# A change to a kernel

A Trainium2 kernel in raw Bass. Each change is traced through the code before it is run; then its result is given, and at the end why.

## The inputs

From the reference program:

~~~python
D_MODEL = 1024
BATCH = 1
SEQ = 256
DEPTH = 1
CTX_LEN = 256
GRID_W = 64
D_MIX = D_MODEL
ATTN_WIDTH = D_MIX // 2
SSM_WIDTH = D_MIX - ATTN_WIDTH
HEAD_DIM = 64
N_Q_HEADS = ATTN_WIDTH // HEAD_DIM
N_KV_HEADS = N_Q_HEADS // 4
KV_WIDTH = N_KV_HEADS * HEAD_DIM
Q_BLOCK = 128
ATTN_SCALE = HEAD_DIM ** -0.5
ROPE_THETA = 10000.0
ROPE_HALF = HEAD_DIM // 2
ROPE_FREQS = ROPE_HALF // 2
SSM_GROUP = 16
N_SSM_GROUPS = SSM_WIDTH // SSM_GROUP
SSM_STATE = 64
N_DIRS = 2
NORM_EPS = 1e-6
Q_END = ATTN_WIDTH
K_END = Q_END + KV_WIDTH
V_END = K_END + KV_WIDTH
GA_END = V_END + ATTN_WIDTH
U_END = GA_END + SSM_WIDTH
IN_WIDTH = U_END + SSM_WIDTH
kernel_name = 'hymba_gqa_s5_diffusion_layer'
~~~

The reference program's inputs, by name, type and shape:

~~~text
x: float32 [1, 256, 1024]
c: float32 [1, 1024]
ctx: float32 [1, 256, 1024]
c_ctx: float32 [1024]
w_ada: float32 [1, 1024, 3072]
b_ada: float32 [1, 3072]
pre_norm: float32 [1, 1024]
post_norm: float32 [1, 1024]
w_in: float32 [1, 1024, 2304]
q_norm: float32 [1, 64]
k_norm: float32 [1, 64]
ssm_lam_re: float32 [1, 2, 32, 64]
ssm_lam_im: float32 [1, 2, 32, 64]
ssm_log_dt: float32 [1, 2, 32]
ssm_b_re: float32 [1, 2, 32, 64, 16]
ssm_b_im: float32 [1, 2, 32, 64, 16]
ssm_c_re: float32 [1, 2, 32, 16, 64]
ssm_c_im: float32 [1, 2, 32, 16, 64]
ssm_d: float32 [1, 32, 16]
w_glu: float32 [1, 512, 512]
b_glu: float32 [1, 512]
w_out: float32 [1, 1024, 1024]
~~~

## The kernel

This version passes the check below. Parts that the changes do not touch are left out, as marked.

~~~python
from contextlib import ExitStack
import concourse.bass as bass
from concourse import mybir
ALU = mybir.AluOpType
ACT = mybir.ActivationFunctionType
F32 = mybir.dt.float32
AX_X = mybir.AxisListType.X
P = 128
D = 1024
KT = D // P
S_LAT = 256
S_CTX = 256
TOK = S_CTX + S_LAT
HD = 64
NH = 8
NKV = 2
KEYT = TOK // P
EPS = 1e-6
G = 32
SP_ = 16
L = 8
NC = S_LAT // L
TAPS = L + 1
SEG = 4
NJ = NC // SEG
ROW = 2 * SEG * 2 * G
GW = G * SP_
SSM_N = 64
Q0, KV0, GA0, U0, GS0 = 0, 512, 768, 1280, 1792
BW = 256
BLK = KT * BW
SLOTS = 5
STREAM = ([("ada", b) for b in (0, 4, 1, 5, 2, 6, 3, 7)]
          + [("u", 0), ("u", 1), ("kv", 0), ("q", 0), ("q", 1), ("ga", 0), ("ga", 1), ("gs", 0), ("gs", 1)]
          + [("ada", 8), ("ada", 9), ("ada", 10), ("ada", 11)]
          + [("T", 0), ("T", 1), ("glu", 0), ("x", 0)]
          + [("out", b) for b in range(4)])
PLACE = {key: n for n, key in enumerate(STREAM)}
def last_reader(n):
    kind, b = STREAM[n]
    if kind == "ada":
        return ("ada", n) if n < 8 else ("gate", b - 8)
    return {"u": ("u", 4 * b + 3), "kv": ("kv", 3), "q": ("q", b), "ga": ("ga", 2 * b + 1),
            "gs": ("gs", 2 * b + 1), "T": ("y", 1), "glu": ("glu", 3)}[kind]
USES = {}
RESULTS = {}
def _results():
    USES.clear()
    RESULTS.clear()
    def put(key, bank):
        USES[bank] = USES.get(bank, 0) + 1
        RESULTS[key] = (bank, USES[bank])
    for b in range(8):
        put(("ada", b), b % 2)
        put(("mT", b), (4, 7)[b % 2])
    for k in range(KT):
        put(("xT", k), 2 + k % 2)
    for n in range(8):
        put(("u", n), n % 2)
        put(("phi", n, 0), 5)
        put(("phi", n, 1), 6)
    for n in range(8):
        put(("UT", n), 2 + n % 2)
    for n in range(8):
        put(("S", n), (4, 7)[n % 2])
    for n in range(4):
        put(("kv", n), n % 2)
    for n in range(2):
        put(("q", n), 5 + n)
    put(("M", 0), 4)
    put(("M", 1), 7)
    put(("M0", 0), 2)
    for n in range(4):
        put(("ga", n), n % 2)
    put(("kT", 0), 3)
    put(("qT", 0), 2)
    put(("qT", 1), 7)
    for n in range(2 * NH):
        put(("sc", n), 4 + n % 3)
        put(("pt", n), 2 + n % 2)
    for n in range(NH // 2):
        put(("o", n), 7)
    for kind, count in (("gs", 4), ("gate", 4), ("gb", 2), ("y", 2), ("yT", 2)):
        for n in range(count):
            put((kind, n), n % 2)
    for n in range(4):
        put(("glu", n), (0, 1, 6, 7)[n])
    for n in range(4):
        put(("out", n), (4, 5, 2, 3)[n])
_results()
BESIDE = [[("gs", 0)], [("gs", 1)], [("gs", 2)], [("gs", 3)], [("gate", n) for n in range(4)],
          [("gb", 0), ("gb", 1)], [("y", 0)], [("y", 1)], [], []]
TWO_PI = 6.283185307179586
PI32 = 3.1415925
INV_2PI = 1.0 / TWO_PI
ROUND = 12582912.0
C1 = 6.28125
C2 = 0.0019350051879882812
C3 = TWO_PI - C1 - C2
MISC = 2
FIRST = {"cc": 2 * KT, "bias": 2 * KT, "pre": KT, "lam": 3 * G}
TABLES = {"quad": P, "id16": SP_, "d": 8, "bglu": 4, "rope": 4 * HD}
def bcast(ap, at, n):
    dims = [list(d) for d in ap.ap]
    dims.insert(at, [0, n])
    return bass.AP(ap.tensor, ap.offset, dims)
def columns(ap, widths):
    views, at = {}, 0
    for name, width in widths.items():
        views[name] = ap[:, at:at + width]
        at += width
    return views
def hymba_layer(nc, x, first_in, ctx_in, w_ada, b_ada_g, post, w_in, qk_norm, bc_in, w_glu, w_out,
                ident_in, tables_in, out):
    kernel_scratch = nc.dram_tensor("toeplitz_rows", [G, SP_, (2 * L - 1) * SP_], F32, kind="Internal")
    rows = kernel_scratch.ap()
    with ExitStack() as stack:
        def sb(name, *shape):
            return stack.enter_context(nc.sbuf_tensor(name, [P, *shape], F32))
        def sem(name):
            return stack.enter_context(nc.semaphore(name))
        ps = stack.enter_context(nc.psum_tensor("ps", [P, 8, 512], F32))
# ... lines 123 to 127 left out
        U = sb("U", G, 2 * NC)
        early = sb("early", 4096)
        qT_mem = sb("qT_mem", NH * S_LAT)
        kT = sb("kT", TOK)
        V = sb("V", KEYT, NKV * HD)
# ... lines 133 to 141 left out
        silu_c = sb("silu_c", KT, 32)
        ssq = sb("ssq", 40)
        rstd = sb("rstd", 40)
        mhalf = sb("mhalf", 32)
        red = sb("red", 8, 2, 2)
        mshift = sb("mshift", KT, 2)
        mgain = sb("mgain", KT, 2)
        nmax = sb("nmax", 2 * NH)
        rsum = sb("rsum", 2 * NH)
        rinv = sb("rinv", 2 * NH)
        first = sb("first", sum(FIRST.values()))
        ccb, bias_ada, pre, lam = columns(first, FIRST).values()
        ccb = ccb.rearrange("p (v k) -> p v k", v=2)
        lam = lam.rearrange("p (i g) -> p i g", i=3)
        tables = sb("tables", sum(TABLES.values()))
        quad, id16, dcol, bglu, ropes = columns(tables, TABLES).values()
        ropes = ropes.rearrange("p (t r d) -> p t r d", t=2, r=2)
        hT = hT_mem[:, :].rearrange("p (k t) -> p k t", k=KT)
        phi = phi_mem[:, :].rearrange("p (g r n) -> p g r n", g=G, r=2)
        S = scan_mem[:, :].rearrange("p (j b s r g) -> p j b s r g", j=NJ, b=2, s=SEG, r=2)
        phiT = scan_mem[:, 0:2048].rearrange("p (b g r t q) -> p b g r t q", b=2, g=4, r=2, t=L)
        vt = scan_mem[:, 2048:4096].rearrange("p (i n) -> p i n", i=4)
        xc = early[:, :].rearrange("p (i d) -> p i d", i=4)
        u_sb = early[:, 0:2048].rearrange("p (g t q) -> p g t q", g=G, t=4)
        neg_c = bc_mem[:, 0:2, :]
        b_blk = early[:, 2048:4096].rearrange("p (r g n) -> p r g n", r=2, g=G)
        raw = early[:, 0:1280].rearrange("p (t n) -> p t n", t=2)
        rot_a = early[:, 1280:1920]
        prob = early[:, 0:2048].rearrange("p (i n) -> p i n", i=4)
        ga = early[:, 2048:3072].rearrange("p (i t) -> p i t", i=4)
        gs = early[:, 3072:4096].rearrange("p (i t) -> p i t", i=4)
        m_ada = V[:, :, :].rearrange("p a b -> p (a b)")[:, 0:512].rearrange("p (b n) -> p b n", b=2)
        w8 = pw
        qT = qT_mem[:, :].rearrange("p (h t) -> p h t", h=NH)
        merged = phi_mem[:, 0:2048].rearrange("p (k t) -> p k t", k=KT)
        hprev = phi_mem[:, 2048:4096].rearrange("p (c r g) -> p c r g", c=NC, r=2)
        PT = phi_mem[:, 4096:8192].rearrange("p (b h k t) -> p b h k t", b=2, h=2, k=KEYT)
        pool_t = pool_mem[:, 0:1024].rearrange("p (i n) -> p i n", i=2)
        m_rows = pool_mem[:, :].rearrange("p (g n) -> p g n", g=8)
        gate_m = bc_mem[:, 0:2, :].rearrange("p a b -> p (a b)")
        post_b = bc_mem[:, 2:4, :].rearrange("p a b -> p (a b)")
        y_sb = hT_mem[:, 0:1024].rearrange("p (t g q) -> p t g q", g=8, t=L)
        yT = hT_mem[:, 1024:2048].rearrange("p (j t c) -> p j t c", j=4, t=L)
        gpost = hT_mem[:, 2048:3072]
        sig = hT_mem[:, 3072:4096].rearrange("p (i t c) -> p i t c", i=4, t=L)
        e_phi = kT[:, :].rearrange("p (t r g) -> p t r g", t=L, r=2)
        prod = bc_mem[:, 0:2, :].rearrange("p c (a g) -> p (c a) g", g=G)
        qsum = kT[:, :].rearrange("p (a g) -> p a g", g=G)
        brow = scan_mem[:, 2048:3072]
        rot_b = scan_mem[:, 3072:3712]
        o_sb = scan_mem[:, 0:2048].rearrange("p (i d) -> p i d", i=2)
        a4 = sb("a4", 4, G)
        a64 = sb("a64", 4, G)
        carry = small[:, 0:4 * SEG - 4, :].rearrange("p (m r) g -> p m r g", r=2)
        skip = sb("skip", 8, SP_)
        sq_junk = sb("sq_junk", HD)
        sq_out = early[:, 0:512]
        slot_loaded = [sem(f"slot_loaded{s}") for s in range(SLOTS)]
        bank_filled = [sem(f"bank_filled{b}") for b in range(8)]
        bank_drained = [sem(f"bank_drained{b}") for b in range(8)]
        first_loaded = sem("first_loaded")
        ident_loaded = sem("ident_loaded")
        xc_loaded = [sem(f"xc_loaded{i}") for i in range(4)]
        bc_loaded = sem("bc_loaded")
        misc_loaded = sem("misc_loaded")
        post_loaded = sem("post_loaded")
        brow_loaded = sem("brow_loaded")
        silu_zeroed = sem("silu_zeroed")
        silu_ready = sem("silu_ready")
        dt_ready = sem("dt_ready")
        damp_ready = sem("damp_ready")
        mag_ready = sem("mag_ready")
        angle_ready = sem("angle_ready")
        trig_ready = sem("trig_ready")
        ssx_ready = sem("ssx_ready")
        rstdx_ready = sem("rstdx_ready")
        xn_ready = sem("xn_ready")
        h_ready = sem("h_ready")
        phiT_ready = sem("phiT_ready")
        epsi_ready = sem("epsi_ready")
        bh_ready = sem("bh_ready")
        pool_consts = sem("pool_consts")
        psi_ready = sem("psi_ready")
        bblk_ready = sem("bblk_ready")
        skip_ready = sem("skip_ready")
        rows_written = sem("rows_written")
        ssqk_ready = sem("ssqk_ready")
        rstdqk_ready = sem("rstdqk_ready")
        w8_ready = sem("w8_ready")
        scan_step = sem("scan_step")
        carry_step = sem("carry_step")
# ... lines 233 to 239 left out
        sig_ready = sem("sig_ready")
        sso_ready = sem("sso_ready")
        sso_sum = sem("sso_sum")
        rstdo_ready = sem("rstdo_ready")
        o_ready = sem("o_ready")
        out_written = sem("out_written")
        dve_step = sem("dve_step")
        act_step = sem("act_step")
        pool_step = sem("pool_step")
        def filled(eng, key):
            bank, use = RESULTS[key]
            eng.wait_ge(bank_filled[bank], use)
            return bank
        def drained(eng, key):
            bank, use = RESULTS[key]
            eng.wait_ge(bank_drained[bank], use)
        def block_of(key):
            return ring[:, PLACE[key] % SLOTS, :]
        def loaded(eng, key):
            n = PLACE[key]
            eng.wait_ge(slot_loaded[n % SLOTS], LOADS[key])
        LOADS = {}
        per_slot = [0] * SLOTS
        for n, key in enumerate(STREAM):
            per_slot[n % SLOTS] += 16 * (L if key[0] == "T" else 1)
            LOADS[key] = per_slot[n % SLOTS]
        block = stack.enter_context(nc.Block())
        @block.sync
        def _(sp):
            def cols(w, c0):
                return w.rearrange("(k p) n -> p k n", p=P)[:, :, c0:c0 + BW]
            sources = {"ada": (w_ada, 0), "u": (w_in, U0), "kv": (w_in, KV0), "q": (w_in, Q0),
                       "ga": (w_in, GA0), "gs": (w_in, GS0), "out": (w_out, 0)}
            sp.dma_start(first[:, :], first_in).then_inc(first_loaded, 16)
            sp.dma_start(ident[:, :], ident_in).then_inc(ident_loaded, 16)
            for i in range(4):
                src = (ctx_in, x)[i // 2]
                sp.dma_start(xc[:, i, :], src[(i % 2) * P:(i % 2 + 1) * P, :]).then_inc(xc_loaded[i], 16)
            for n, key in enumerate(STREAM):
                kind, b = key
                if n == 2:
                    sp.dma_start(bc_mem[:, :, :], bc_in).then_inc(bc_loaded, 16)
                if n >= SLOTS:
                    filled(sp, last_reader(n - SLOTS))
                dst = ring[:, n % SLOTS, :]
                done = slot_loaded[n % SLOTS]
                if kind in sources:
                    w, c0 = sources[kind]
                    sp.dma_start(dst.rearrange("p (k n) -> p k n", k=KT), cols(w, c0 + b * BW)).then_inc(done, 16)
                elif kind == "glu":
                    sp.dma_start(dst.rearrange("p (k n) -> p k n", k=4),
                                 w_glu.rearrange("(k p) n -> p k n", p=P)).then_inc(done, 16)
                elif kind == "x":
                    sp.dma_start(dst.rearrange("p (k n) -> p k n", k=2),
                                 x.rearrange("(k p) n -> p k n", p=P)).then_inc(done, 16)
                else:
                    if b == 0:
                        sp.wait_ge(rows_written, 16 * 12)
                    for t in range(L):
                        src = rows.rearrange("g q n -> q g n")[:, b * 16:b * 16 + 16, (L - 1 - t) * SP_:(2 * L - 1 - t) * SP_]
                        sp.dma_start(dst.rearrange("p (g n) -> p g n", g=16)[t * SP_:(t + 1) * SP_],
                                     src).then_inc(done, 16)
            for t in range(2):
                sp.wait_ge(o_ready, 2 * (t + 1))
                sp.dma_start(out[t * P:(t + 1) * P, :], o_sb[:, t, :]).then_inc(out_written, 16)
            sp.wait_ge(out_written, 32)
        @block.gpsimd
        def _(pool):
            steps = [0]
            def step(ins):
                steps[0] += 1
                ins.then_inc(pool_step, 1)
                return steps[0]
            pool.memset(silu_c[:, :, :], 0.0).then_inc(silu_zeroed, 1)
            pool.memset(mhalf[:, :], -0.5).then_inc(pool_consts, 1)
            pool.memset(bh[:, :, GW:GW + SP_], 0.0).then_inc(pool_consts, 1)
            pool.memset(pw[:, 0, 0, :], 1.0).then_inc(pool_consts, 1)
            pool.memset(pw[:, 0, 1, :], 0.0).then_inc(pool_consts, 1)
            pool.memset(qT[:, :, :], 0.0).then_inc(qT_zeroed, 1)
            def rsqrt(n0, n1, ready, count):
                s = step(pool.tensor_scalar(rstd[:, n0:n1], ssq[:, n0:n1], 1.0 / count, EPS, ALU.mult, ALU.add))
                pool.wait_ge(pool_step, s)
                pool.tensor_tensor(rstd[:, n0:n1], rstd[:, n0:n1], mhalf[:, 0:n1 - n0], ALU.pow).then_inc(ready, 1)
            pool.wait_ge(pool_consts, 4)
            for half in range(2):
                pool.wait_ge(ssx_ready, 2 * half + 2)
                rsqrt(2 * half, 2 * half + 2, rstdx_ready, D)
            pool.wait_ge(bc_loaded, 16)
            pool.wait_ge(epsi_ready, 2)
            pool.wait_ge(bh_ready, 1)
            s = step(pool.tensor_scalar(neg_c[:, :, :], bc_mem[:, 2:4, :], -1.0, 0.0, ALU.mult, ALU.add))
            pool.wait_ge(pool_step, s)
            def cmat(ap, g0):
                return bcast(ap[:, g0 * SP_:(g0 + 4) * SP_].rearrange("p (g q) -> p g q", g=4), 2, L)
            def power(r, g0):
                return bcast(e_psi[:, :, r, g0:g0 + 4].rearrange("p t g -> p g t"), 3, SP_)
            def spread_b():
                filled(pool, ("xT", KT - 1))
                s = step(pool.memset(b_blk[:, :, :, :], 0.0))
                pool.wait_ge(pool_step, s)
                for r in range(2):
                    for d in range(2):
                        pool.tensor_copy(b_blk[d * 64:(d + 1) * 64, r, :, d * SP_:(d + 1) * SP_],
                                         bh[d * 64:(d + 1) * 64, r, 0:GW].rearrange("p (g q) -> p g q", g=G))\
                            .then_inc(bblk_ready, 1)
                        pool.wait_ge(bblk_ready, 2 * r + d + 1)
            added = [0, 0]
            for g0 in range(0, G, 4):
# ... lines 348 to 357 left out
                for r in range(2):
                    pool.wait_ge(pool_step, made[r])
                    added[r] = step(pool.tensor_tensor(out_[r], out_[r], tmp[r], ALU.add))
            step(pool.tensor_copy(psi[:, 0, :, 0, :], bc_mem[:, 2, :].rearrange("p (g q) -> p g q", g=G)))
            pool.wait_ge(pool_step, steps[0])
# ... lines 363 to 370 left out
            for key in (("M", 0), ("M", 1), ("M0", 0)):
                drained(pool, key)
            for j in range(4):
                for p0, c0, c1, r0 in ((0, 0, SP_, L - 1), (0, SP_, L * SP_, L), (SP_, 2 * SP_, TAPS * SP_, 0)):
                    dst = rows.rearrange("g q n -> q g n")[:, j * 8:j * 8 + 8, r0 * SP_:r0 * SP_ + c1 - c0]
                    pool.dma_start(dst, m_rows[32 * j + p0:32 * j + p0 + SP_, :, c0:c1]).then_inc(rows_written, 16)
            pool.wait_ge(hprev_ready, 8)
            pool.dma_start(brow[0:1, :], b_ada_g).then_inc(brow_loaded, 16)
            for t in range(2):
                pool.wait_ge(sso_sum, t + 1)
                rsqrt(36 + t, 37 + t, rstdo_ready, D)
        @block.scalar
        def _(act):
            def load(dst, src, s):
                act.dma_start(dst, src).then_inc(s, 16)
            load(tables[:, :], tables_in, misc_loaded)
            load(gains[:, :, :], bass.AP(qk_norm.tensor, qk_norm.offset, [[0, P], [HD, 2], [1, HD]]), misc_loaded)
# ... lines 388 to 395 left out
            for i in range(4):
                act.wait_ge(xc_loaded[i], 16)
                if i:
                    act.wait_ge(ssx_ready, i)
                act.activation(phi_mem[:, 0:1024], xc[:, i, :], ACT.Square, accum_out=ssq[:, i:i + 1]).then_inc(ssx_ready, 1)
            def copy_xT(k):
                bank = filled(act, ("xT", k))
                act.activation(hT[:, k, :], ps[:, bank, :], ACT.Copy).then_inc(bank_drained[bank], 1)
            def copy_ada(b):
                bank = filled(act, ("ada", b))
                if b >= 2:
                    filled(act, ("mT", b - 2))
                act.activation(m_ada[:, b % 2, :], ps[:, bank, 0:BW], ACT.Copy).then_inc(bank_drained[bank], 1)
            def copy_phi(n):
                for h in range(2):
                    bank = filled(act, ("phi", n, h))
                    act.activation(phi[:, 4 * n + 2 * h:4 * n + 2 * h + 2, :, :].rearrange("p g r n -> p (g r n)"),
                                   ps[:, bank, :], ACT.Copy).then_inc(bank_drained[bank], 1)
# ... lines 414 to 444 left out
            def act_chain(ins):
                chain[0] += 1
                ins.then_inc(act_step, 1)
                act.wait_ge(act_step, chain[0])
            for n in range(4):
                bank = filled(act, ("kv", n))
                dst = kc_raw[:, n, :] if n < 2 else raw[:, n - 2, 512:640]
                act_chain(act.activation(dst, ps[:, bank, 0:P], ACT.Copy))
                act.activation(V[:, n, :], ps[:, bank, P:2 * P], ACT.Copy).then_inc(bank_drained[bank], 1)
            for t in range(2):
                bank = filled(act, ("q", t))
                act.activation(raw[:, t, 0:512], ps[:, bank, :], ACT.Copy).then_inc(bank_drained[bank], 1)
            for t in range(2):
                drained(act, ("q", t))
                for h in range(10):
                    act_chain(act.activation(sq_junk[:, :], raw[:, t, h * HD:(h + 1) * HD], ACT.Square,
                                             accum_out=ssq[:, 4 + 10 * t + h:5 + 10 * t + h]))
                act.activation(sq_junk[:, :], kc_raw[:, t, 0:HD], ACT.Square,
                               accum_out=ssq[:, 24 + 2 * t:25 + 2 * t]).then_inc(ssqk_ready, 1)
                act.wait_ge(ssqk_ready, 2 * t + 1)
                act.activation(sq_junk[:, :], kc_raw[:, t, HD:2 * HD], ACT.Square,
                               accum_out=ssq[:, 25 + 2 * t:26 + 2 * t]).then_inc(ssqk_ready, 1)
                act.wait_ge(ssqk_ready, 2 * t + 2)
            for h in range(2):
# ... lines 469 to 477 left out
            for t in range(2):
                bank = filled(act, ("qT", t))
                for half in range(2):
                    rows_ = slice(64 * half, 64 * half + 64)
                    ins = act.activation(qT[rows_, 4 * half:4 * half + 4, t * P:(t + 1) * P],
# ... lines 483 to 487 left out
            def copy_pt(n):
                bank = filled(act, ("pt", n))
                h, t = n // 2, n % 2
                if h >= 4:
                    act.wait_ge(bank_filled[7], RESULTS[("o", h // 2 - 2)][1])
                act.activation(PT[:, (h // 2) % 2, h % 2, :, t * P:(t + 1) * P],
                               ps[:, bank, :].rearrange("p (k t) -> p k t", k=KEYT), ACT.Copy).then_inc(bank_drained[bank], 1)
# ... lines 495 to 530 left out
            for n in range(4):
                bank = filled(act, ("out", n))
                if n:
                    act.wait_ge(sso_ready, n)
                act.activation(sq_out[:, :], ps[:, bank, :], ACT.Square, accum_out=ssq[:, 28 + n:29 + n]).then_inc(sso_ready, 1)
        @block.vector
        def _(dve):
            steps = [0]
            def step(ins):
                steps[0] += 1
                ins.then_inc(dve_step, 1)
                return steps[0]
            def settle(s=None):
                dve.wait_ge(dve_step, steps[0] if s is None else s)
# ... lines 545 to 577 left out
            settle()
            ts(sm(9), sm(7), -1.0, TWO_PI / 4, ALU.mult, ALU.add).then_inc(angle_ready, 1)
            step(tt(sm(12), lr, lr, ALU.mult))
            step(tt(sm(13), li, li, ALU.mult))
# ... lines 582 to 604 left out
            for i in range(4):
                dve.wait_ge(rstdx_ready, i // 2 + 1)
                ts(xc[:, i, :], xc[:, i, :], rstd[:, i:i + 1], None, ALU.mult).then_inc(xn_ready, 1)
            dve.wait_ge(pool_consts, 4)
            def double(tab, n):
                m = min(n, tab.shape[1] - 1 - n)
                t4 = [vt[:, i, 0:m * G].rearrange("p (e g) -> p e g", g=G) for i in range(4)]
                cmul(tab[:, n + 1:n + 1 + m, 0, :], tab[:, n + 1:n + 1 + m, 1, :], tab[:, 1:1 + m, 0, :], tab[:, 1:1 + m, 1, :],
                     bcast(tab[:, n, 0, :], 1, m), bcast(tab[:, n, 1, :], 1, m), t4)
                settle()
# ... lines 615 to 621 left out
            def gq(ap):
                return ap.rearrange("p (g q) -> p g q", g=G)
            def phi_batch(n):
# ... lines 625 to 640 left out
                settle(s2)
                tt(o[:, :, 1], t[2], t[3], ALU.add).then_inc(phiT_ready, 1)
                dve.wait_ge(phiT_ready, 2 * n + 2)
            def ada_reduce(n):
                b = STREAM[n][1]
                bank = filled(dve, ("mT", n))
                dve.tensor_reduce(red[:, b, :, :], ps[:, bank, 0:2 * P].rearrange("p (f j v) -> p f v j", f=2, j=4)[:, :, 0:2, :],
                                  AX_X, ALU.add).then_inc(bank_drained[bank], 1)
            def modulate(pair):
                bank, use = RESULTS[("mT", 2 * pair + 1)]
                dve.wait_ge(bank_drained[bank], use)
                f = slice(2 * pair, 2 * pair + 2)
                step(tt(mshift[:, f, :], red[:, pair, :, :], bcast(bias_ada[:, f], 2, 2), ALU.add))
                step(tt(mgain[:, f, :], red[:, 4 + pair, :, :],
                        bcast(bias_ada[:, 8 + 2 * pair:10 + 2 * pair], 2, 2), ALU.add))
                settle()
                step(stt(mgain[:, f, :], mgain[:, f, :], 1.0, bcast(pre[:, f], 2, 2), ALU.add, ALU.mult))
                settle()
                for k in (2 * pair, 2 * pair + 1):
                    drained(dve, ("xT", k))
                    for v, c0 in ((1, 0), (0, S_CTX)):
                        o = hT[:, k, c0:c0 + 256]
                        ts(o, o, mgain[:, k, v:v + 1], mshift[:, k, v:v + 1], ALU.mult, ALU.add).then_inc(h_ready, 1)
            def discretise_b():
                tmp = [vt[:, i, :].rearrange("p (g q) -> p g q", g=G) for i in range(4)]
                dve.wait_ge(bc_loaded, 16)
                cmul(gq(bh[:, 0, 0:GW]), gq(bh[:, 1, 0:GW]), bcast(sm(20), 2, SP_), bcast(sm(21), 2, SP_),
                     gq(bc_mem[:, 0, :]), gq(bc_mem[:, 1, :]), tmp, last=bh_ready)
                dve.wait_ge(bh_ready, 1)
# ... lines 670 to 680 left out
            def as_matrix(m, re, im):
                step(dve.tensor_copy(m[:, 0, :], re))
                step(dve.tensor_copy(m[:, 2, :], im))
                step(ts(m[:, 1, :], im, -1.0, None, ALU.mult))
                settle()
# ... lines 686 to 692 left out
            for n in range(8):
                drained(dve, ("S", n))
            dve.wait_ge(psi_ready, 1)
            nb = 2 * SEG
            def chunk(mat, b, prev, here, out_, signal, done):
                p_, q_ = prod[:, 0:4 * b, :], qsum[:, 0:2 * b, :]
                matv = bcast(mat[:, :, :].rearrange("p (o k) g -> p o (k g)", o=2), 1, b)
                pk = p_.rearrange("p (b k) g -> p k b g", k=2)
                tt(p_.rearrange("p (b o k) g -> p b o (k g)", b=b, o=2), matv,
                   bcast(prev.rearrange("p (b n) -> p b n", b=b), 2, 2), ALU.mult).then_inc(signal, 1)
                dve.wait_ge(signal, done + 1)
                tt(q_, pk[:, 0], pk[:, 1], ALU.add).then_inc(signal, 1)
                dve.wait_ge(signal, done + 2)
                tt(out_, here, q_.rearrange("p b g -> p (b g)"), ALU.add).then_inc(signal, 1)
            chunk(a4, nb, scan_mem[:, 0:ROW], scan_mem[:, ROW:2 * ROW], scan_mem[:, ROW:2 * ROW], scan_step, 0)
            with dve.Fori(1, NJ - 1) as j:
# ... lines 709 to 725 left out
            for r in range(2):
# ... lines 727 to 729 left out
                settle()
                step(tt(t1, t1, t2, ALU.subtract if r == 0 else ALU.add))
                settle()
                for d, j_first, j_rest, order in ((0, 0, slice(1, NJ), slice(None)),
                                                  (1, NJ - 1, slice(NJ - 2, None, -1), slice(None, None, -1))):
                    h = slice(64 * d, 64 * d + 64)
                    dve.tensor_copy(hp[h, j_first, order, r, :], t1[h, 0]).then_inc(hprev_ready, 1)
                    tt(hp[h, j_rest, order, r, :], t1[h, 1:NJ], S[h, 0:NJ - 1, 1, :, r, :], ALU.add).then_inc(hprev_ready, 1)
                dve.wait_ge(hprev_ready, 4 * (r + 1))
            bank = filled(dve, ("M0", 0))
            dve.wait_ge(skip_ready, 1)
            tt(m_rows[:, :, 0:SP_], ps[:, bank, 0:8 * SP_].rearrange("p (g n) -> p g n", g=8), skip[:, :, :], ALU.add)\
                .then_inc(bank_drained[bank], 1)
            dve.wait_ge(misc_loaded, 16 * MISC)
# ... lines 744 to 746 left out
            for t in range(2):
                k3 = kc_raw[:, t, :].rearrange("p (h d) -> p h d", h=NKV)
                step(tt(k3, k3, bcast(rstd[:, 24 + 2 * t:26 + 2 * t], 2, HD), ALU.mult))
                settle()
                tt(k3, k3, bcast(gains[:, 1, :], 1, NKV), ALU.mult).then_inc(rot_ready, 1)
            for t in range(2):
                h3 = raw[:, t, :].rearrange("p (h d) -> p h d", h=10)
                a3 = rot_a.rearrange("p (h d) -> p h d", h=10)
                step(tt(h3, h3, bcast(rstd[:, 4 + 10 * t:14 + 10 * t], 2, HD), ALU.mult))
                settle()
                step(tt(h3[:, 0:8], h3[:, 0:8], bcast(gains[:, 0, :], 1, 8), ALU.mult))
# ... lines 758 to 762 left out
                for s_ in range(2):
                    for half in range(2):
                        sin = ropes[:, t, 1, half * 32 + s_ * 16:half * 32 + s_ * 16 + 16]
                        step(tt(b5[:, s_, half::2], h5[:, 1 - s_, half::2], bcast(sin, 1, 10), ALU.mult))
                settle()
                tt(raw[:, t, 0:512].rearrange("p (i half d) -> p half i d", half=2, d=HD),
                   rot_a[:, 0:512].rearrange("p (half i d) -> p half i d", half=2, d=HD),
                   rot_b[:, 0:512].rearrange("p (half i d) -> p half i d", half=2, d=HD), ALU.add).then_inc(rot_ready, 1)
                tt(raw[:, t, 512:640], rot_a[:, 512:640], rot_b[:, 512:640], ALU.add).then_inc(rot_ready, 1)
                dve.wait_ge(rot_ready, 4 + 2 * t)
            def norm(n):
                bank, use = RESULTS[("sc", n)]
                dve.wait_ge(bank_drained[bank], use)
                step(dve.reciprocal(rinv[:, n:n + 1], rsum[:, n:n + 1]))
                settle()
                ts(prob[:, n % 4, :], prob[:, n % 4, :], rinv[:, n:n + 1], None, ALU.mult).then_inc(prob_ready, 1)
            def merge_attn(i):
                bank = filled(dve, ("o", i))
                if i == 0:
                    for n in range(4):
                        drained(dve, ("ga", n))
                tt(merged[:, i, :], ps[:, bank, 0:S_LAT], ga[:, i, :], ALU.mult).then_inc(bank_drained[bank], 1)
            for s in range(NH + 2):
                if s < NH:
                    for t in range(2):
                        n = 2 * s + t
                        bank = filled(dve, ("sc", n))
                        dve.tensor_reduce(nmax[:, n:n + 1], ps[:, bank, :], AX_X, ALU.max, negate=True).then_inc(max_ready, 1)
                    norm(2 * s)
                    norm(2 * s + 1)
                for kind, h in BESIDE[s]:
                    if kind == "gb":
                        dve.wait_ge(post_loaded, 16)
                        bank = filled(dve, ("gb", h))
                        tt(gpost[:, h * 512:(h + 1) * 512], ps[:, bank, :], post_b[:, h * 512:(h + 1) * 512], ALU.mult)\
                            .then_inc(bank_drained[bank], 1)
                if s >= 3 and s % 2 == 1:
                    merge_attn((s - 3) // 2)
            for h in range(2):
                bank = filled(dve, ("yT", h))
                dve.tensor_copy(yT[:, :, 4 * h:4 * h + 4, :].rearrange("p j t c -> p t j c"),
                                ps[:, bank, :].rearrange("p (t j c) -> p t j c", t=4, j=4)).then_inc(bank_drained[bank], 1)
            dve.wait_ge(gs_ready, 1)
            for h in range(2):
                drained(dve, ("yT", h))
            for n in range(4):
                dve.wait_ge(sig_ready, n + 1)
                step(tt(sig[:, n], sig[:, n], yT[:, n], ALU.mult))
                settle()
                tt(merged[:, 4 + n, :].rearrange("p (c t) -> p t c", t=L), sig[:, n],
                   gs[:, n, :].rearrange("p (c t) -> p t c", t=L), ALU.mult).then_inc(merged_ssm, 1)
            loaded(dve, ("x", 0))
            xr = block_of(("x", 0)).rearrange("p (t n) -> p t n", t=2)
            for h in range(2):
                drained(dve, ("gb", h))
            for t in range(2):
                dve.wait_ge(sso_ready, 2 * t + 2)
                tt(ssq[:, 36 + t:37 + t], ssq[:, 28 + 2 * t:29 + 2 * t], ssq[:, 29 + 2 * t:30 + 2 * t], ALU.add).then_inc(sso_sum, 1)
                dve.wait_ge(rstdo_ready, t + 1)
                for h in range(2):
                    bank, _ = RESULTS[("out", 2 * t + h)]
                    c = slice(512 * h, 512 * h + 512)
                    step(stt(o_sb[:, t, c], ps[:, bank, :], rstd[:, 36 + t:37 + t], gpost[:, c], ALU.mult, ALU.mult))
                    settle()
                    tt(o_sb[:, t, c], o_sb[:, t, c], xr[:, t, c], ALU.add).then_inc(o_ready, 1)
        @block.tensor
        def _(pe):
            mm = pe.matmul
            def free(key):
                bank, use = RESULTS[key]
                if use > 1:
                    pe.wait_ge(bank_drained[bank], use - 1)
                return bank
            def fill(ins, bank):
                ins.then_inc(bank_filled[bank], 1)
            def ada(n, key, b):
                bank = free(key)
                loaded(pe, ("ada", b))
                w = block_of(("ada", b)).rearrange("p (k n) -> p k n", k=KT)
                for k in range(KT):
                    j = k % 4
                    last = mm(ps[32 * j:32 * j + 32, bank, 0:BW], silu_c[:, k, :], w[:, k, :], start=k < 4, stop=k >= 4)
                fill(last, bank)
            def turn_ada(n):
                bank = free(("mT", n))
                drained(pe, ("ada", n))
                for f in range(2):
                    last = pe.transpose(ps[:, bank, f * P:(f + 1) * P], m_ada[:, n % 2, f * P:(f + 1) * P], ident[:, :])
                fill(last, bank)
            def turn_x(k):
                bank = free(("xT", k))
                for i in range(4):
                    if k == 0:
                        pe.wait_ge(xn_ready, i + 1)
                    last = pe.transpose(ps[:, bank, i * P:(i + 1) * P], xc[:, i, k * P:(k + 1) * P], ident[:, :])
                fill(last, bank)
            pe.wait_ge(ident_loaded, 16)
            pe.wait_ge(silu_ready, 1)
            def turn_phi(n):
                pe.wait_ge(phiT_ready, 2 * n + 2)
                for h in range(2):
                    bank = free(("phi", n, h))
                    for i in range(4):
                        g, r = 2 * h + i // 2, i % 2
                        last = pe.transpose(ps[:, bank, i * P:(i + 1) * P],
                                            phiT[:, n % 2, g, r].rearrange("p t q -> p (t q)"), ident[:, :])
                    fill(last, bank)
# ... lines 870 to 879 left out
            def project_u(n):
                b, t = n // 4, n % 4
                bank = free(("u", n))
                loaded(pe, ("u", b))
                w = block_of(("u", b)).rearrange("p (k n) -> p k n", k=KT)
                for k in range(KT):
                    if n == 0:
                        pe.wait_ge(h_ready, 4 * (k // 2) + 2 * (k % 2) + 2)
                    last = mm(ps[:, bank, 0:BW], hT[:, k, t::4], w[:, k, :], start=k == 0, stop=k == KT - 1)
                fill(last, bank)
# ... lines 890 to 893 left out
            for n in range(8):
                drained(pe, ("u", n))
            for n in range(8):
                bank = free(("UT", n))
# ... lines 898 to 901 left out
            for n in range(8):
                drained(pe, ("phi", n, 0))
                drained(pe, ("phi", n, 1))
            for n in range(8):
                bank = free(("S", n))
                r, g0 = n // 4, (n % 4) * 8
                for i in range(8):
                    g = g0 + i
                    drained(pe, ("UT", g // 4))
                    ug = U[:, g, :].rearrange("p (b j) -> p b j", b=2)
                    for d in range(2):
                        last = mm(ps[64 * d:64 * d + 64, bank, i * 64:(i + 1) * 64].rearrange("p (b j) -> p b j", b=2),
                                  phi[:, g, r, 64 * d:64 * d + 64], ug if d == 0 else ug[:, :, ::-1], start=True, stop=True)
                fill(last, bank)
            def project(key, wkey, cols, c0, off=0, done=True):
                bank, use = RESULTS[key]
                if off == 0:
                    free(key)
                loaded(pe, wkey)
                w = block_of(wkey).rearrange("p (k n) -> p k n", k=KT)
                for k in range(KT):
                    last = mm(ps[:, bank, off:off + BW], hT[:, k, c0:c0 + P], w[:, k, :], start=k == 0, stop=k == KT - 1)
                if done:
                    fill(last, bank)
            def project_T(key, wkey, c0):
                bank = free(key)
                loaded(pe, wkey)
                w = block_of(wkey).rearrange("p (k n) -> p k n", k=KT)
                for k in range(KT):
                    last = mm(ps[:, bank, 0:S_LAT], w[:, k, c0:c0 + P], hT[:, k, S_CTX:TOK], start=k == 0, stop=k == KT - 1)
                fill(last, bank)
            for n in range(4):
                project(("kv", n), ("kv", 0), None, n * P)
            for b in range(2):
                for t in range(2):
                    project(("q", t), ("q", b), None, S_CTX + t * P, off=b * BW, done=b == 1)
            pe.wait_ge(bblk_ready, 4)
            pe.wait_ge(psi_ready, 1)
# ... lines 940 to 971 left out
            def scores(n):
                h, t = n // 2, n % 2
                bank = free(("sc", n))
                if n == 0:
                    drained(pe, ("kT", 0))
                    drained(pe, ("qT", 0))
                    drained(pe, ("qT", 1))
                fill(mm(ps[:, bank, :], qT[:, h, t * P:(t + 1) * P], kT[:, :], start=True, stop=True), bank)
            def turn_probs(n):
                bank = free(("pt", n))
                pe.wait_ge(prob_ready, n + 1)
                for k in range(KEYT):
                    last = pe.transpose(ps[:, bank, k * P:(k + 1) * P], prob[:, n % 4, k * P:(k + 1) * P], ident[:, :])
                fill(last, bank)
            def attend(i):
                bank = free(("o", i))
                for n in range(4 * i, 4 * i + 4):
                    drained(pe, ("pt", n))
                kv = i // 2
                for k in range(KEYT):
                    for e in range(2):
                        last = mm(ps[64 * e:64 * e + 64, bank, 0:S_LAT], V[:, k, kv * HD:(kv + 1) * HD], PT[:, i % 2, e, k, :],
                                  start=k == 0, stop=k == KEYT - 1)
                fill(last, bank)
            def gate_rows(h):
                bank = free(("gb", h))
                if h == 0:
                    for n in range(4):
                        drained(pe, ("gate", n))
                    pe.wait_ge(misc_loaded, 16 * MISC)
                    pe.wait_ge(brow_loaded, 16)
                c = slice(512 * h, 512 * h + 512)
                mm(ps[:, bank, :], quad[:, :], gate_m[:, c], start=True, stop=False)
                fill(mm(ps[:, bank, :], quad[0:1, :], brow[0:1, c], start=False, stop=True), bank)
            def ssm_out(h):
                bank = free(("y", h))
                if h == 0:
                    pe.wait_ge(hprev_ready, 8)
                    loaded(pe, ("T", 0))
                    loaded(pe, ("T", 1))
                for i in range(4):
                    for part in range(3):
                        for j in range(4):
# ... lines 1015 to 1017 left out
                            else:
                                T = block_of(("T", g // 16)).rearrange("p (g n) -> p g n", g=16)
                                a, b = U[:, g, NC:2 * NC], T[:, g % 16, :]
                            last = mm(ps[32 * j:32 * j + 32, bank, i * P:(i + 1) * P], a, b, start=part == 0, stop=part == 2)
                fill(last, bank)
            for s in range(NH + 2):
                if s < NH:
                    scores(2 * s)
                    scores(2 * s + 1)
                for kind, n in BESIDE[s]:
                    if kind == "gs":
                        project_T(("gs", n), ("gs", n // 2), (n % 2) * P)
                    elif kind == "gate":
                        ada(n, ("gate", n), 8 + n)
                    elif kind == "gb":
                        gate_rows(n)
                    else:
                        ssm_out(n)
                if 1 <= s <= NH:
                    turn_probs(2 * s - 2)
                    turn_probs(2 * s - 1)
                if s >= 3 and s % 2 == 1:
                    attend((s - 3) // 2)
            def project_out(b, t, half):
                loaded(pe, ("out", b))
                key = ("out", 2 * t + b // 2)
                bank = RESULTS[key][0]
                if b % 2 == 0 and half == 0:
                    free(key)
                w = block_of(("out", b)).rearrange("p (k n) -> p k n", k=KT)
                for k in range(4 * half, 4 * half + 4):
                    last = mm(ps[:, bank, (b % 2) * BW:(b % 2 + 1) * BW], merged[:, k, t * P:(t + 1) * P], w[:, k, :],
                              start=k == 0 and b % 2 == 0, stop=k == KT - 1 and b % 2 == 1)
                if b % 2 == 1 and half == 1:
                    fill(last, bank)
            for i in range(4):
                drained(pe, ("o", i))
            for b in range(2):
                project_out(b, 0, 0)
                project_out(b, 1, 0)
            drained(pe, ("y", 0))
            drained(pe, ("y", 1))
            for h in range(2):
                bank = free(("yT", h))
                for i in range(4):
                    last = pe.transpose(ps[:, bank, i * P:(i + 1) * P], y_sb[:, 4 * h + i].rearrange("p g q -> p (g q)"), ident[:, :])
                fill(last, bank)
            project_out(2, 0, 0)
            project_out(2, 1, 0)
            drained(pe, ("yT", 0))
            drained(pe, ("yT", 1))
            loaded(pe, ("glu", 0))
            w = block_of(("glu", 0)).rearrange("p (k n) -> p k n", k=4)
            for n in range(4):
                bank = free(("glu", n))
                for k in range(4):
                    last = mm(ps[:, bank, 0:S_LAT], w[:, k, n * P:(n + 1) * P], yT[:, k].rearrange("p t c -> p (t c)"),
                              start=k == 0, stop=k == 3)
                fill(last, bank)
            project_out(3, 0, 0)
            project_out(3, 1, 0)
# ... lines 1079 to 1082 left out
def kernel(x, c, ctx, c_ctx, w_ada, b_ada, pre_norm, post_norm, w_in, q_norm, k_norm,
# ... lines 1084 to 1092 left out
    def states(a):
        a = np.asarray(a)[0]
        return np.moveaxis(a, 2, 1).reshape(P, -1)
# ... lines 1096 to 1125 left out
    for name, a in arrays.items():
        arrays[name] = np.ascontiguousarray(a)
        args[name] = nc.dram_tensor(name, arrays[name].shape, F32, kind="ExternalInput").ap()
    args["out"] = nc.dram_tensor("out", (S_LAT, D), F32, kind="ExternalOutput").ap()
# ... lines 1130 to 1133 left out
~~~

## The check

Each version is built for the chip and then run in the instruction-level simulator with its race detector on. The run must end, and the outputs must be finite and agree with the reference within bounds. A version can fail by a data race, a semaphore race, a deadlock, NaN or inf, wrong values, a read of memory that it has not written, or a refusal by the build. The simulator fills memory that was never written with NaN and refuses most reads of bytes that still belong to an earlier tile.

## Change 1, to the kernel above

~~~diff
--- before.py
+++ after.py
@@ -33,7 +33,7 @@
 STREAM = ([("ada", b) for b in (0, 4, 1, 5, 2, 6, 3, 7)]
           + [("u", 0), ("u", 1), ("kv", 0), ("q", 0), ("q", 1), ("ga", 0), ("ga", 1), ("gs", 0), ("gs", 1)]
           + [("ada", 8), ("ada", 9), ("ada", 10), ("ada", 11)]
-          + [("T", 0), ("T", 1), ("glu", 0), ("x", 0)]
+          + [("T", 0), ("T", 1), ("glu", 0)]
           + [("out", b) for b in range(4)])
 PLACE = {key: n for n, key in enumerate(STREAM)}
 def last_reader(n):
@@ -89,7 +89,7 @@
         put(("out", n), (4, 5, 2, 3)[n])
 _results()
 BESIDE = [[("gs", 0)], [("gs", 1)], [("gs", 2)], [("gs", 3)], [("gate", n) for n in range(4)],
-          [("gb", 0), ("gb", 1)], [("y", 0)], [("y", 1)], [], []]
+          [("gb", 0)], [("gb", 1)], [("y", 0)], [], [("y", 1)]]
 TWO_PI = 6.283185307179586
 PI32 = 3.1415925
 INV_2PI = 1.0 / TWO_PI
@@ -173,6 +173,7 @@
         m_ada = V[:, :, :].rearrange("p a b -> p (a b)")[:, 0:512].rearrange("p (b n) -> p b n", b=2)
         w8 = pw
         qT = qT_mem[:, :].rearrange("p (h t) -> p h t", h=NH)
+        xr = qT_mem[:, :].rearrange("p (t n) -> p t n", t=2)
         merged = phi_mem[:, 0:2048].rearrange("p (k t) -> p k t", k=KT)
         hprev = phi_mem[:, 2048:4096].rearrange("p (c r g) -> p c r g", c=NC, r=2)
         PT = phi_mem[:, 4096:8192].rearrange("p (b h k t) -> p b h k t", b=2, h=2, k=KEYT)
@@ -205,6 +206,7 @@
         bc_loaded = sem("bc_loaded")
         misc_loaded = sem("misc_loaded")
         post_loaded = sem("post_loaded")
+        x_loaded = sem("x_loaded")
         brow_loaded = sem("brow_loaded")
         silu_zeroed = sem("silu_zeroed")
         silu_ready = sem("silu_ready")
@@ -281,6 +283,9 @@
                     sp.dma_start(bc_mem[:, :, :], bc_in).then_inc(bc_loaded, 16)
                 if n >= SLOTS:
                     filled(sp, last_reader(n - SLOTS))
+                if key == ("out", 2):
+                    filled(sp, ("sc", 2 * NH - 1))
+                    sp.dma_start(xr[:, :, :], x.rearrange("(t p) n -> p t n", p=P)).then_inc(x_loaded, 16)
                 dst = ring[:, n % SLOTS, :]
                 done = slot_loaded[n % SLOTS]
                 if kind in sources:
@@ -289,9 +294,6 @@
                 elif kind == "glu":
                     sp.dma_start(dst.rearrange("p (k n) -> p k n", k=4),
                                  w_glu.rearrange("(k p) n -> p k n", p=P)).then_inc(done, 16)
-                elif kind == "x":
-                    sp.dma_start(dst.rearrange("p (k n) -> p k n", k=2),
-                                 x.rearrange("(k p) n -> p k n", p=P)).then_inc(done, 16)
                 else:
                     if b == 0:
                         sp.wait_ge(rows_written, 16 * 12)
@@ -300,9 +302,11 @@
                         sp.dma_start(dst.rearrange("p (g n) -> p g n", g=16)[t * SP_:(t + 1) * SP_],
                                      src).then_inc(done, 16)
             for t in range(2):
-                sp.wait_ge(o_ready, 2 * (t + 1))
-                sp.dma_start(out[t * P:(t + 1) * P, :], o_sb[:, t, :]).then_inc(out_written, 16)
-            sp.wait_ge(out_written, 32)
+                for h in range(2):
+                    sp.wait_ge(o_ready, 2 * t + h + 1)
+                    c = slice(512 * h, 512 * h + 512)
+                    sp.dma_start(out[t * P:(t + 1) * P, c], o_sb[:, t, c]).then_inc(out_written, 16)
+            sp.wait_ge(out_written, 64)
         @block.gpsimd
         def _(pool):
             steps = [0]
@@ -811,20 +815,22 @@
                 settle()
                 tt(merged[:, 4 + n, :].rearrange("p (c t) -> p t c", t=L), sig[:, n],
                    gs[:, n, :].rearrange("p (c t) -> p t c", t=L), ALU.mult).then_inc(merged_ssm, 1)
-            loaded(dve, ("x", 0))
-            xr = block_of(("x", 0)).rearrange("p (t n) -> p t n", t=2)
             for h in range(2):
                 drained(dve, ("gb", h))
+            dve.wait_ge(x_loaded, 16)
             for t in range(2):
+                scaled = []
+                for h in range(2):
+                    bank = filled(dve, ("out", 2 * t + h))
+                    c = slice(512 * h, 512 * h + 512)
+                    scaled.append(step(tt(o_sb[:, t, c], ps[:, bank, :], gpost[:, c], ALU.mult)))
                 dve.wait_ge(sso_ready, 2 * t + 2)
                 tt(ssq[:, 36 + t:37 + t], ssq[:, 28 + 2 * t:29 + 2 * t], ssq[:, 29 + 2 * t:30 + 2 * t], ALU.add).then_inc(sso_sum, 1)
                 dve.wait_ge(rstdo_ready, t + 1)
                 for h in range(2):
-                    bank, _ = RESULTS[("out", 2 * t + h)]
                     c = slice(512 * h, 512 * h + 512)
-                    step(stt(o_sb[:, t, c], ps[:, bank, :], rstd[:, 36 + t:37 + t], gpost[:, c], ALU.mult, ALU.mult))
-                    settle()
-                    tt(o_sb[:, t, c], o_sb[:, t, c], xr[:, t, c], ALU.add).then_inc(o_ready, 1)
+                    settle(scaled[h])
+                    stt(o_sb[:, t, c], o_sb[:, t, c], rstd[:, 36 + t:37 + t], xr[:, t, c], ALU.mult, ALU.add).then_inc(o_ready, 1)
         @block.tensor
         def _(pe):
             mm = pe.matmul
@@ -1046,12 +1052,12 @@
                     free(key)
                 w = block_of(("out", b)).rearrange("p (k n) -> p k n", k=KT)
                 for k in range(4 * half, 4 * half + 4):
+                    if b == 0 and t == 0 and half == 0:
+                        drained(pe, ("o", k))
                     last = mm(ps[:, bank, (b % 2) * BW:(b % 2 + 1) * BW], merged[:, k, t * P:(t + 1) * P], w[:, k, :],
                               start=k == 0 and b % 2 == 0, stop=k == KT - 1 and b % 2 == 1)
                 if b % 2 == 1 and half == 1:
                     fill(last, bank)
-            for i in range(4):
-                drained(pe, ("o", i))
             for b in range(2):
                 project_out(b, 0, 0)
                 project_out(b, 1, 0)
~~~

### Trace

1. The hunks, in the diff's order.
   - `STREAM` loses `("x", 0)`, so the out blocks move from entries 25–28 to 24–27.
   - `BESIDE` moves gb 1 to s=6, y 0 to s=7 and y 1 to s=9.
   - A new view `xr` covers all of `qT_mem`.
   - A new semaphore `x_loaded` is added.
   - SP loads x into `xr` before out block 2, and the old x branch goes.
   - The output store becomes four half-row DMAs, with a final count of 64.
   - DVE multiplies the out PSUM by `gpost` before the row statistic, then one `stt` applies `rstd` and adds `xr`.
   - PE waits on `("o", k)` inside the first `project_out`.

2. Does the shorter stream break ring reuse? The entries are ada 0–7, u 8–9, kv 10, q 11–12, ga 13–14, gs 15–16, ada 17–20, T 21–22, glu 23 and out 24–27. Glu takes slot 3 and waits for the reader of entry 18, gate 1. Out 0 takes slot 4 and waits for entry 19, gate 2. Out 1 takes slot 0 and waits for gate 3. Out 2 takes slot 1 and waits for entry 21, T 0, whose reader is `("y", 1)`; out 3 takes slot 2 and waits for T 1, also `("y", 1)`. `last_reader` is called for entries 0 to 22 only, so every kind it meets is in its table. `LOADS` and `block_of` are computed from the same list. Reuse is covered.

3. Does `BESIDE` break bank order or make a cycle? It still has ten entries for s=0..9. `RESULTS` gives bank 0 the order gs0, gs2, gate0, gate2, gb0, y0, yT0, glu0, and bank 1 the matching odd series. PE still issues in that order. DVE reads the same list and takes gb 0 at s=5 and gb 1 at s=6. At s=9 PE issues y 1, then `attend(3)`, which needs pt 14 and 15; their transposes were issued at s=8. SP needs y 1 before out 2, but PE's first use of out 2 comes after the y drains, and out 0 and out 1 need only gates 2 and 3. No printed wait runs backwards. The ACT loop that drains y lies in lines left out and `ssm_out` is partly left out, so that part is not guessed at.

4. Can the x load overwrite live `qT`? `qT_mem` holds 8 × 256 = 2048 floats per partition, and `xr` is 2 × 1024, so the sizes match. The last printed reader is `scores(15)`, whose matmul carries `fill(..., bank)`. Bank is 4 + 15 % 3 = 4, and SP executes `filled(sp, ("sc", 2 * NH - 1))` before the DMA. The increment is attached to the matmul, and matmuls complete in program order as the Trainium skill's TensorE page states, so all sixteen reads are over. The ACT writes of `qT` precede them through `drained(pe, ("qT", 0))` and its partner. On the read side, DVE waits `x_loaded` 16, and a single DMA raises that semaphore. Row t·128+p goes to `xr[p, t]`, which matches output row block t.

5. Is `o_sb` free when written earlier? It is `scan_mem[:, 0:2048]`. The earlier tenants there are phiT and S. The last printed reads of S are DVE's own `hprev` adds, closed by `dve.wait_ge(hprev_ready, 4 * (r + 1))`. `brow` starts at 2048 and `rot_b` at 3072, outside the range.

6. Arithmetic and step counts. Previously the result was ps·rstd·gpost + x; now it is (ps·gpost)·rstd + x, which is equal up to rounding. `tt(o_sb, ps, gpost)` has one PSUM input, and the `stt` has SBUF operands with a `[P, 1]` scalar. `settle(scaled[0])` waits for the first product and `settle(scaled[1])` for the second; both increments come from DVE's ordered queue. `rstd` column 36+t is guarded by `rstdo_ready`, t+1.

7. Output stores. `o_ready` reaches 1, 2, 3 and 4 as halves finish, and SP waits 2t+h+1, which is 1, 2, 3, 4. Each store reads only its finished half. Four DMAs of 16 make 64, and the only wait on `out_written` is for that full total.

8. PE's moved waits. In the first call k runs 0..3, with `drained(pe, ("o", k))` before the matmul reading `merged[:, k]`. DVE's `merge_attn` attaches that increment. Calls for t=1 or later blocks follow on PE after all four waits. Every `merged` slice below 4 is covered, and the start flag on k=0 is unchanged.

9. The moved PSUM read on DVE. The old code executed `dve.wait_ge(sso_ready, 2 * t + 2)` before it touched the out banks, so ACT's two Square passes had finished. The new code reads after `filled(dve, ("out", 2 * t + h))` only; the `sso_ready` wait now follows both products. On ACT stands `bank = filled(act, ("out", n))`, then, for n above 0, `act.wait_ge(sso_ready, n)`, then `act.activation(sq_out[:, :], ps[:, bank, :], ACT.Square, ...)`.

10. Does anything else order the two reads? For n=0 both engines wait on `bank_filled[4]` at the same value, and both then read `ps[:, 4, :]` over 128 partitions and 512 columns. ACT waits on nothing DVE raises after its read; DVE's preceding waits, the gb drains and `x_loaded`, come from elsewhere. For n=1 the bank is 5: ACT waits `sso_ready` 1, its own, while DVE waits for the fill only. For t=1 the banks are 2 and 3. DVE reaches them after `rstdo_ready` 1, which implies `sso_ready` 2, but ACT's reads n=2 and n=3 are still unordered with DVE's. The pair is therefore open on all four banks.

11. Are two reads harmless here? The bytes do not change, so an ordinary read–read pair would be. In PSUM it is not: the Trainium skill's PSUM page says that ScalarE and VectorE in one bank and quadrant at once raise `PSUM_COLLISION`, reads against reads included, with wrong data for colliding readers. Both operands here span all four quadrants. The removed order was the only printed guard.

12. Weighing. Ring reuse, the `qT_mem` takeover, store counts and PE waits close on printed lines. The first fault expected is the out bank read by DVE and ACT at once, beginning with bank 4 for n=0, since both are released by the same fill. The remaining doubt is whether the run's checks report two reads of one bank; if not, the values would agree. The forecast is a PSUM bank conflict.

Verdict before the run: it fails with a data race (chance of passing: 23 in 100).

### Result

The version failed with a data race.

~~~text
PsumBankConflict: PSUM bank conflict (core 0): Activation READ(ps) and the earlier DVE READ(ps) both use PSUM bank 4, partitions 0-31, and nothing orders them: the earlier instruction is DVE instruction #312 and engine Activation is only synchronized with DVE instructions through #311.
Prior Instruction I-1244 : DVE TensorTensor wait:S[bank_filled4]>=16 out=[dt.float32@scan_mem_set:[[4096, 128], [1, 512]]] in=[dt.float32@ps_set+2048:[[4096, 128], [1, 512]], dt.float32@hT_mem_set+2048:[[4096, 128], [1, 512]]] op=AluOpType.mult  update:S[dve_step]++1
Current Instruction I-663 : ACT Activation wait:S[bank_filled4]>=16 out=[dt.float32@early_set:[[4096, 128], [1, 512]], dt.float32@ssq_set+28:[[40, 128], [1, 1]]] in=[dt.float32@ps_set+2048:[[4096, 128], [1, 512]], 0, 1, 0] func=ActivationFunctionType.Square  update:S[sso_ready]++1
~~~

## Trying a fix

Steps 9 and 10 found this fault. The "Current Instruction" I-663 is the ACT Square for n=0; the "Prior Instruction" I-1244 is DVE's `tt` product, #312. Both wait only `bank_filled4` >= 16. A repair must put each product behind ACT's Square of the same bank: `sso_ready` at 2t+h+1, on all four out banks.

~~~diff
--- before.py
+++ after.py
@@ -823,4 +823,5 @@
                 for h in range(2):
                     bank = filled(dve, ("out", 2 * t + h))
+                    dve.wait_ge(sso_ready, 2 * t + h + 1)
                     c = slice(512 * h, 512 * h + 512)
                     scaled.append(step(tt(o_sb[:, t, c], ps[:, bank, :], gpost[:, c], ALU.mult)))
~~~

The increment number 2t+h+1 of `sso_ready` comes from the Square of bank `("out", 2t+h)`, so banks 4, 5, 2 and 3 each see ACT before DVE, and the product still precedes the row statistic. ACT waits on nothing DVE raises there, so no cycle appears. The counts are unchanged. What remains is a second fault in the half-row stores or the x load, which the printed waits seem to cover. Chance of passing: 91 in 100.

The patched version passed the check.

The run confirms that with `sso_ready` at 2t+h+1 before each product the build, the race checks and the values pass; it was not run on a chip. The patch cures the fault on all four out banks, and the kept `filled` wait adds no order. It gives up each product's overlap with its own bank's Square, and the second product of a row now stands between that Square and the `ssq` sum. The try says that a repair must put each product behind the Square. That is stricter than the rule: the two reads need an order, and making ACT's Square wait for DVE's product of that bank would give one too. The moved `BESIDE` entries, the x load and the half-row stores were run only together, not one by one.

## Why change 1 failed

The rule that decides the case is in the Trainium skill's PSUM page: ScalarE and VectorE reads of one bank and quadrant collide, reads against reads included, and colliding readers mostly get wrong data. Before the change, `dve.wait_ge(sso_ready, 2 * t + 2)` stood ahead of the `stt` that read the bank. Results on a chip would be at risk whenever the two reads overlap, which the shared release makes likely; not run there.

The trace in hindsight. The forecast was right. Step 9 decided it by finding the `sso_ready` wait moved behind the products, step 10 by showing that nothing else orders the pair, and step 11 by applying the read–read rule. The result settles step 12's doubt: the check does report two unordered reads of one PSUM bank. It confirms bank 4 only; step 10's banks 5, 2 and 3 follow from the code, and no message shows them. Step 3 left the ACT drain of y and part of `ssm_out` open; the patched version keeps the new `BESIDE` and passes, so no simulator failure came from there. No second fault showed.

To carry over. When a change moves a VectorE read of PSUM ahead of a wait on ScalarE, check whether that wait was the only order between the two engines on that bank and quadrant; a shared wait for the TensorE fill does not order two readers.
